# A change to a kernel

A Trainium2 kernel in Tile for eight cores. Each change is traced through the code before it is run; then its result is given, and at the end why.

## The inputs

From the reference program:

~~~python
D_MODEL = 1024
BATCH = 1
SEQ = 128
DEPTH = 2
DEC_BATCH = 1
DEC_SEQ = 512
PAST_LEN = 128
GRID_W = 64
MLA_HEADS = 8
Q_LORA = 384
KV_LORA = 256
QK_NOPE = 64
QK_ROPE = 32
V_HEAD = 64
MLA_W = MLA_HEADS * V_HEAD
SOFTMAX_SCALE = (QK_NOPE + QK_ROPE) ** -0.5
ROPE_BASE = 10000.0
Q_BLOCK = 128
CONV_W = 256
CONV_K = 31
GMLP_W = 256
GMLP_GROUPS = 4
GMLP_CHUNK = 128
POOL_W = 256
POOL_WINDOWS = (2, 4, 8, 16)
POOL_GROUPS = 4
N_BRANCH = 4
D_FF = 2816
FFN_K = 3
NORM_EPS = 1e-6
OFF_KV = Q_LORA
OFF_CONV = OFF_KV + KV_LORA + QK_ROPE
OFF_GMLP = OFF_CONV + 2 * CONV_W
OFF_POOL = OFF_GMLP + 2 * GMLP_W
OFF_GATE = OFF_POOL + POOL_W
D_IN = OFF_GATE + N_BRANCH * D_MODEL
kernel_name = "hybrid_diffusion_parallel_mla_conv_gmlp_pool_step"
~~~

The reference program's inputs, by name, type and shape, before any split over the cores:

~~~text
x_prompt: bfloat16 [1, 128, 1024]
x_sample: bfloat16 [1, 512, 1024]
cache_ckv: bfloat16 [1, 2, 128, 256]
cache_kpe: bfloat16 [1, 2, 128, 32]
c: bfloat16 [1, 1024]
c_ctx: bfloat16 [1024]
ada_w: bfloat16 [2, 1024, 6144]
ada_b: bfloat16 [2, 6144]
pre_mix_g: bfloat16 [2, 1024]
post_mix_g: bfloat16 [2, 1024]
pre_ffn_g: bfloat16 [2, 1024]
post_ffn_g: bfloat16 [2, 1024]
w_in: bfloat16 [2, 1024, 6048]
b_gate: bfloat16 [2, 4096]
q_norm_g: bfloat16 [2, 384]
w_q_b: bfloat16 [2, 384, 768]
kv_norm_g: bfloat16 [2, 256]
w_kv_b: bfloat16 [2, 256, 1024]
w_o_mla: bfloat16 [2, 512, 1024]
conv_dw: bfloat16 [2, 31, 256]
conv_dw_b: bfloat16 [2, 256]
conv_ln_g: bfloat16 [2, 256]
conv_ln_b: bfloat16 [2, 256]
w_conv_out: bfloat16 [2, 256, 1024]
gmlp_ln_g: bfloat16 [2, 256]
gmlp_ln_b: bfloat16 [2, 256]
gmlp_ws: bfloat16 [2, 4, 128, 128]
gmlp_bs: bfloat16 [2, 4, 128]
w_gmlp_out: bfloat16 [2, 256, 1024]
pool_w: bfloat16 [2, 4, 64, 64]
pool_scale: bfloat16 [2, 256]
w_pool_out: bfloat16 [2, 256, 1024]
w_out: bfloat16 [2, 1024, 1024]
ffn_up: bfloat16 [2, 1024, 5632]
ffn_dw: bfloat16 [2, 3, 5632]
ffn_dw_b: bfloat16 [2, 5632]
ffn_down: bfloat16 [2, 2816, 1024]
~~~

## The kernel

This version passes the check below. Parts that the changes do not touch are left out, as marked.

~~~python
import numpy as np
import ml_dtypes
import concourse.bass as bass
from concourse import mybir
ALL = ("core_a", "core_b", "hbm")
GROUPS = [list(range(8))]
BF = mybir.dt.bfloat16
F32 = mybir.dt.float32
AF = mybir.ActivationFunctionType
ALU = mybir.AluOpType
AX = mybir.AxisListType
EPS = 1e-6
L = 2
WKVN = 1
RINGN = 9
SCALE = 96 ** -0.5
WINDOWS = (2, 4, 8, 16)
def input_shard_spec():
    return {
        "x_sample": (None, ALL, None),
        "x_prompt": (None, ALL, None),
        "ada_w": (None, None, ALL),
        "ada_b": (None, ALL),
    }
# ... lines 25 to 56 left out
def _perm_tables():
    t = np.zeros((128, 3, 128), np.float32)
    for m in range(128):
        d = m % 32
        sw = d + 8 if (d // 8) % 2 == 0 else d - 8
        t[d, 0, m] = 1.0
        t[sw, 1, m] = 1.0
        t[m - d + sw, 2, m] = 1.0
    return t
def kernel(tc, ins, outs):
# ... lines 67 to 74 left out
    with ExitStack() as st:
# ... lines 76 to 83 left out
        def PB():
            return big.tile([128, 2, 512], F32, name="pb", tag="pb")
        def PS(shape=(128, 512), dt=F32):
            return sml.tile(list(shape), dt, name="ps", tag="ps")
        def mm(out, lhsT, rhs, start, stop):
            return nc.tensor.matmul(out, lhsT=lhsT, rhs=rhs, start=start, stop=stop)
        def chunk(shape):
            return ring.tile(shape, BF, name="chunk", tag="chunk")
        V, S, G = nc.vector, nc.scalar, nc.gpsimd
        crow = pp.tile([16, 128], BF, name="crow")
        nc.scalar.dma_start(out=crow[0:8, :], in_=ins["c"][0].rearrange("(k p) -> k p", p=128))
        eye = pp.tile([128, 128], BF, name="eye")
        nc.sync.dma_start(out=eye[:], in_=eye_d[:, :])
        nc.scalar.dma_start(out=crow[8:16, :], in_=ins["c_ctx"].rearrange("(k p) -> k p", p=128))
        xr = wk.tile([80, 1024], BF, name="xr", tag="olat")
        nc.scalar.dma_start(out=xr[0:64, :], in_=ins["x_sample"][0])
        nc.scalar.dma_start(out=xr[64:80, :], in_=ins["x_prompt"][0])
        ones = pp.tile([128, 128], BF, name="ones")
        V.memset(ones[:], 1.0)
        onesf = pp.tile([80, 128], F32, name="onesf")
        V.memset(onesf[:], 1.0)
        frac = pp.tile([128, 1], BF, name="frac")
        V.memset(frac[:], 1.0 / 1024)
        msq = [pp.tile([80, 1], F32, name=f"msq{i}") for i in range(2)]
        nhalf = pp.tile([80, 2], F32, name="nhalf")
        V.memset(nhalf[:], -0.5)
        xT = pp.tile([128, 8, 80], F32, name="xT")
        QN = pp.tile([128, 4, 2, 80], BF, name="QN")
        V.memset(QN[:], 0.0)
        QPE = pp.tile([128, 2, 8, 64], BF, name="QPE")
        V.memset(QPE[:], 0.0)
        QPP = pp.tile([128, 8, 16], BF, name="QPP")
        V.memset(QPP[:], 0.0)
        eyef = pp.tile([128, 128], F32, name="eyef")
        V.tensor_copy(eyef[:], eye[:])
        P2b = pp.tile([128, 672], BF, name="P2b")
        V.memset(P2b[:], 1.0)
        E2 = pp.tile([128, 10, 672], BF, name="E2")
# ... lines 122 to 124 left out
        def ld(out, in_):
            if lead[0] is None:
                return nc.sync.dma_start(out=out, in_=in_)
            with tc.issue_after(lead[0].ins):
                return nc.sync.dma_start(out=out, in_=in_)
        class Queue:
            def dma_start(self, out, in_):
                return ld(out, in_)
        spq = Queue()
        def load_ada(l, after=None):
            o = []
            for i in range(2):
                t = chunk([128, 4, 768])
                if after is not None and i == 0:
                    hold(t, after, G)
                d = spq.dma_start(out=t[:], in_=ins["ada_w"][l, i * 512:(i + 1) * 512].rearrange("(k p) n -> p k n", p=128))
                if after is not None and i == 0:
                    lead[0] = d
                o.append(t)
            return o
        def load_params(l, e1, e2):
            d = {}
            ab = lw.tile([6, 128], BF, name="ab", tag="ab", bufs=2)
            e1.dma_start(out=ab[:], in_=ins["ada_b"][l].rearrange("(k p) -> k p", p=128))
            d["ab"] = ab
            pr = lw.tile([39, 128], BF, name="pr", tag="pr", bufs=2)
            for nm, a, n, e in (("pre_mix_g", 0, 8, e1), ("post_mix_g", 8, 8, e2), ("pre_ffn_g", 16, 8, e2),
                                ("post_ffn_g", 24, 8, e2), ("pool_scale", 32, 2, e2),
                                ("q_norm_g", 34, 3, e2), ("kv_norm_g", 37, 2, e2)):
                e.dma_start(out=pr[a:a + n, :], in_=ins[nm][l].rearrange("(k p) -> k p", p=128))
            d["pr"] = pr
            return d
        def load_params2(l, e1, d):
            bg = lw.tile([4, 128], BF, name="bg", tag="bg", bufs=2)
# ... lines 159 to 161 left out
            cdr = lw.tile([31, 256], BF, name="cdr", tag="cdr", bufs=2)
            e1.dma_start(out=cdr[:], in_=ins["conv_dw"][l])
            d["cdr"] = cdr
            dwr = lw.tile([8, 352], BF, name="dwr", tag="dwr", bufs=2)
# ... lines 166 to 171 left out
            ws = lw.tile([80, 4, 128], BF, name="ws", tag="ws", bufs=2)
# ... lines 173 to 176 left out
            bs = lw.tile([65, 4, 64], BF, name="bs", tag="bs", bufs=2)
# ... lines 178 to 180 left out
            cx = lw.tile([128, 256], BF, name="cx", tag="cx", bufs=2)
            e1.dma_start(out=cx[:], in_=ins["cache_ckv"][0, l])
            d["cx"] = cx
            ck = lw.tile([128, 32], BF, name="ck", tag="ck", bufs=2)
            e1.dma_start(out=ck[:], in_=ins["cache_kpe"][0, l])
            d["ck"] = ck
            pw = lw.tile([128, 2, 128], BF, name="pw", tag="pw", bufs=2)
# ... lines 188 to 193 left out
        def load_bro(l, e1, d):
            br = lw.tile([80, 5, 256], BF, name="bro", tag="bro")
            for i, nm in enumerate(("conv_dw_b", "conv_ln_g", "conv_ln_b", "gmlp_ln_g", "gmlp_ln_b")):
                e1.dma_start(out=br[:, i, :], in_=ins[nm][l].partition_broadcast(80))
            d["bro"] = br
        def load_wq(l, w, after=None):
            t = wk.tile([128, 3, 768], BF, name="wqb", tag="kall")
            if after is not None:
                hold(t, after)
            d = spq.dma_start(out=t[:], in_=ins["w_q_b"][l].rearrange("(k p) n -> p k n", p=128))
            if after is not None:
                lead[0] = d
            w["qb"] = t
            t = lw.tile([128, 2, 1024], BF, name="wkv", tag="wkv", bufs=WKVN)
            spq.dma_start(out=t[:], in_=ins["w_kv_b"][l].rearrange("(k p) n -> p k n", p=128))
            w["kv"] = t
        def hold(t, src, eng=None):
            (eng or V).tensor_copy(t[0:1].rearrange("p a b -> p (a b)")[:, 0:1], src)
        def load_w(l, w, rng=range(4), after=None, eng=None):
            win = ins["w_in"][l].rearrange("(k p) n -> p k n", p=128)
            w.setdefault("in", [])
            for i in rng:
                t = chunk([128, 2, 1952])
                first = after is not None and i == rng[0]
                if first:
                    hold(t, after, eng)
                d = spq.dma_start(out=t[:], in_=win[:, 2 * i:2 * i + 2, 0:1952])
                if first:
                    lead[0] = d
                w["in"].append(t)
        def load_wg(l, w):
            win = ins["w_in"][l].rearrange("(k p) n -> p k n", p=128)
            t = chunk([128, 8, 4, 128])
            spq.dma_start(out=t[:].rearrange("p k b n -> p k (b n)"), in_=win[:, :, bass.ds(pid * 512 + 1952, 512)])
            w["g"] = t
        def alloc_dg(w, after=None):
            w["dg"] = [chunk([128, 31, 128]) for _ in range(2)]
            for t in w["dg"]:
                if after is None:
                    V.memset(t[:, 0, 0:2], 0.0)
                else:
                    hold(t, after)
        def load_w2(l, w, after=None):
            t = chunk([128, 4, 1024])
            if after is not None:
                hold(t, after)
            d = spq.dma_start(out=t[:, 0:2, :], in_=ins["w_gmlp_out"][l].rearrange("(k p) n -> p k n", p=128))
            if after is not None:
                lead[0] = d
            spq.dma_start(out=t[:, 2:4, :], in_=ins["w_pool_out"][l].rearrange("(k p) n -> p k n", p=128))
            w["cd"] = t
            t = lw.tile([128, 2, 1024], BF, name="wb", tag="wb")
            spq.dma_start(out=t[:], in_=ins["w_conv_out"][l].rearrange("(k p) n -> p k n", p=128))
            w["b"] = t
        def load_wa(l, w, after=None):
            t = chunk([128, 4, 1024])
            if after is not None:
                hold(t, after, G)
            d = spq.dma_start(out=t[:], in_=ins["w_o_mla"][l].rearrange("(k p) n -> p k n", p=128))
            if after is not None:
                lead[0] = d
            w["a"] = t
        def load_wo(l, w, after=None):
            w["out"] = []
            for i in range(2):
                t = chunk([128, 4, 1024])
                first = after is not None and i == 0
                if first:
                    hold(t, after, G)
                d = spq.dma_start(out=t[:], in_=ins["w_out"][l, i * 512:(i + 1) * 512].rearrange("(k p) n -> p k n", p=128))
                if first:
                    lead[0] = d
                w["out"].append(t)
        def load_w3(l, w):
            w["up"] = []
            for i in range(2):
                t = chunk([128, 4, 2, 352])
                fu = ins["ffn_up"][l, i * 512:(i + 1) * 512].rearrange("(k p) (g n) -> p k g n", p=128, g=2)
                for g in range(2):
                    spq.dma_start(out=t[:, :, g, :], in_=fu[:, :, g, bass.ds(pid * 352, 352)])
                w["up"].append(t)
            w["dn"] = []
        def load_dn(l, w, rng):
            fd = ins["ffn_down"][l].rearrange("(r m) n -> m r n", r=8)
            for q in rng:
                j, i = q // 2, q % 2
                m = 128 if j < 2 else 96
                t = chunk([128, 4, 1024])
                spq.dma_start(out=t[0:m], in_=fd[j * 128:j * 128 + m, 4 * i:4 * i + 4, :])
                w["dn"].append(t)
        def tr(out, in_, k):
            nc.tensor.transpose(out, in_, eye[0:k, 0:k])
        par = load_params(0, nc.sync, nc.gpsimd)
        ada = load_ada(0)
        W = {}
        load_wg(0, W)
        C = {}
        C["rope"] = pp.tile([128, 2, 80], F32, name="rope")
        nc.sync.dma_start(out=C["rope"][:], in_=rope_d[bass.ds(pid, 1)].rearrange("o p a t -> (o p) a t"))
        C["band"] = pp.tile([80, 3, 4, 80], BF, name="band")
        nc.sync.dma_start(out=C["band"][:], in_=band_d[bass.ds(pid, 1)].rearrange("o p a b t -> (o p) a b t"))
        C["perm"] = pp.tile([128, 3, 128], F32, name="perm")
        nc.sync.dma_start(out=C["perm"][:], in_=perm_d[:, :, :])
        load_params2(0, nc.sync, par)
        load_bro(0, nc.sync, par)
        csf = pp.tile([16, 128], F32, name="csf")
        S.activation(csf[:], crow[:], AF.Silu)
        csb = pp.tile([16, 2, 128], BF, name="csb")
        V.tensor_copy(csb[:, 0, :], csf[:])
        V.tensor_tensor(out=csb[:, 1, :], in0=csf[:], in1=csb[:, 0, :], op=ALU.subtract)
        ps = PS((128, 2, 16), BF)
        for i in range(2):
            tr(ps[:, i, :], csb[:, i, :], 16)
        ct = pp.tile([128, 4, 8], BF, name="ct")
        V.tensor_copy(ct[:], ps[:].rearrange("p i (s k) -> p (i s) k", s=2))
        def cols(rows, n, nm):
            out = lw.tile([128, n], F32, name=nm, tag=nm, bufs=2)
            ps = PS((128, 64), BF)
            tr(ps[:, 0:n], rows[:], n)
            V.tensor_copy(out[:], ps[:, 0:n])
            return out
        def ada_mod(l, ada, ab):
            abc = cols(ab, 6, "abc")
            ps = PS((128, 6, 4))
            for j in range(6):
                for k in range(8):
                    last[1] = mm(ps[:, j, :], ada[k // 4][:, k % 4, j * 128:(j + 1) * 128], ct[:, :, k], k == 0, k == 7)
            mine = lw.tile([128, 6, 2], F32, name="mmine", tag="mmine", bufs=2)
            V.tensor_tensor(out=mine[:], in0=ps[:, :, 0:2], in1=abc[:].unsqueeze(2).to_broadcast([128, 6, 2]), op=ALU.add)
            V.tensor_tensor(out=mine[:], in0=ps[:, :, 2:4], in1=mine[:], op=ALU.add)
            return mine
        def new_allm():
            return lw.tile([128, 8, 12], F32, name="allm", tag="allm", bufs=2)
        def ada_gather(x, allm, mine):
            x.send(allm[:], mine[:].rearrange("p a b -> p (a b)"), "repeat", "R p f -> S p R f")
        def make_mods(l, allm, pc, which=range(4)):
            mv = allm[:].rearrange("p r (j s) -> p (r j) s", s=2).rearrange("p (v k) s -> p v k s", v=6)
            o = {}
            vecs = (("A1", 1, 0, 1.0, 1.0), ("G1", 2, 8, 0.0, 0.5), ("A2", 4, 16, 1.0, 1.0), ("G2", 5, 24, 0.0, 1.0))
            for nm, v, col, add, mul in [vecs[i] for i in which]:
                t = lw.tile([128, 8, 2], F32, name="mt" + nm, tag="mt" + nm, bufs=2)
                gb = pc[:, col:col + 8].unsqueeze(2).to_broadcast([128, 8, 2])
                V.tensor_scalar(t[:], mv[:, v], add, mul, ALU.add, ALU.mult)
                V.tensor_tensor(out=t[:], in0=t[:], in1=gb, op=ALU.mult)
                o[nm] = t[:]
            o["B1"], o["B2"] = mv[:, 0], mv[:, 3]
            return o
        last = [None, None, None, None, None]
        def rstd(parts, keep=None):
            n = len(parts)
            ps = PS((128, 512))
            for i, (sq, nk, _) in enumerate(parts):
                for k in range(nk):
                    mm(ps[0:80, i:i + 1], sq[:, k, :], ones[:, 0:1], k == 0, k == nk - 1)
            ms = wk.tile([80, 2], F32, name="ms", tag="ms", bufs=2)
            rs = wk.tile([80, 2], F32, name="rs", tag="rs", bufs=2)
            for i, (_, _, inv) in enumerate(parts):
                V.tensor_scalar(ms[:, i:i + 1] if keep is None else keep, ps[0:80, i:i + 1], inv, EPS, ALU.mult, ALU.add)
            G.tensor_tensor(out=rs[:, 0:n], in0=ms[:, 0:n] if keep is None else keep, in1=nhalf[:, 0:n], op=ALU.pow)
            dgn = wk.tile([80, 2, 80], F32, name="dgn", tag="dgn", bufs=2)
            for i in range(n):
                V.tensor_scalar(dgn[:, i, :], eyef[0:80, 0:80], rs[:, i:i + 1], None, ALU.mult)
            out = PS((128, 512))
            last[2] = mm(out[:, 0:n * 80], onesf[:], dgn[:, 0:n, :].rearrange("p a t -> p (a t)"), True, True)
            return out
        def by_stream(out, in0, vec, op):
            for c, a, e in ((0, 0, 64), (1, 64, 80)):
                i_ = V.tensor_tensor(out=out[:, :, a:e], in0=in0[:, :, a:e], in1=vec[:, :, c:c + 1].to_broadcast([128, vec.shape[1], e - a]), op=op)
            return i_
        def square(src_ap, nk):
            sq = wk.tile([128, 8, 80], BF, name="sq", tag="sq", bufs=2)
            S.activation(sq[:, 0:nk, :], src_ap, AF.Square)
            return sq
        def scaled(xa, rs, B):
            h = wk.tile([128, 8, 80], BF, name="h", tag="h")
            for b in (0, 4):
                V.tensor_tensor(out=xa[:, b:b + 4], in0=xa[:, b:b + 4], in1=rs[:, 0:80].unsqueeze(1).to_broadcast([128, 4, 80]), op=ALU.mult)
                last[0] = by_stream(h[:, b:b + 4], xa[:, b:b + 4], B[:, b:b + 4], ALU.add)
            return h
        def low_part(h, xa, B):
            by_stream(xa, xa, B, ALU.add)
            hl = wk.tile([128, 8, 80], BF, name="hl", tag="mg")
            V.tensor_tensor(out=hl[:], in0=xa[:], in1=h[:], op=ALU.subtract)
            return hl
        def gained(pbs, Gt):
            sq = wk.tile([128, 8, 80], BF, name="sq", tag="sq", bufs=2)
            z = wk.tile([128, 8, 80], F32, name="xa", tag="xa")
            for b in range(2):
                y = pbs[b][:, 0, 0:320].rearrange("p (k t) -> p k t", t=80)
                S.activation(sq[:, 4 * b:4 * b + 4, :], y, AF.Square)
                by_stream(z[:, 4 * b:4 * b + 4], y, Gt[:, 4 * b:4 * b + 4], ALU.mult)
            return sq, z
        def tok(rs):
            return rs[:, 0:80].unsqueeze(1).to_broadcast([128, 4, 80])
        def post_norm_last(pbs, Gt, inv):
            sq, z = gained(pbs, Gt)
            rs = rstd([(sq, 8, inv)])
            out = wk.tile([128, 8, 80], BF, name="sq", tag="sq", bufs=2)
            for b in (0, 4):
                V.tensor_tensor(out=z[:, b:b + 4], in0=z[:, b:b + 4], in1=tok(rs), op=ALU.mult)
                V.tensor_tensor(out=out[:, b:b + 4], in0=xT[:, b:b + 4], in1=z[:, b:b + 4], op=ALU.add)
            return out
        def spread(col):
            dgn = wk.tile([80, 2, 80], F32, name="dgn", tag="dgn", bufs=2)
            V.tensor_scalar(dgn[:, 0, :], eyef[0:80, 0:80], col, None, ALU.mult)
            out = PS((128, 512))
            last[2] = mm(out[:, 0:80], onesf[:], dgn[:, 0, :], True, True)
            return out
        def post_norm(pbs, Gt, inv, A, B):
            xa = wk.tile([128, 8, 80], F32, name="xn", tag="f640", bufs=4)
            by_stream(xa, xT, A, ALU.mult)
            sq, z = gained(pbs, Gt)
            xz = wk.tile([128, 8, 80], BF, name="xz", tag="mg")
            zz = wk.tile([128, 8, 80], BF, name="sq", tag="sq", bufs=2)
            for b in (0, 4):
                V.scalar_tensor_tensor(xz[:, b:b + 4], xT[:, b:b + 4], 2.0, z[:, b:b + 4], ALU.mult, ALU.mult)
                S.activation(zz[:, b:b + 4], z[:, b:b + 4], AF.Square)
            py = PB()
            for k in range(8):
                prev = mm(py[0:80, 0, 0:1], sq[:, k, :], ones[:, 0:1], k == 0, k == 7)
            ps = PS((128, 512))
            for i, t in enumerate((xz, zz)):
                with tc.issue_after(prev.ins):
                    for k in range(8):
                        prev = mm(ps[0:80, i:i + 1], t[:, k, :], frac[:, 0:1], k == 0, k == 7)
            ms = wk.tile([80, 2], F32, name="ms", tag="ms", bufs=2)
            rs = wk.tile([80, 2], F32, name="rs", tag="rs", bufs=2)
            V.tensor_scalar(ms[:, 0:1], py[0:80, 0, 0:1], inv, EPS, ALU.mult, ALU.add)
            G.tensor_tensor(out=rs[:, 0:1], in0=ms[:, 0:1], in1=nhalf[:, 0:1], op=ALU.pow)
            r1 = spread(rs[:, 0:1])
            new = msq[1]
            msq.reverse()
            V.tensor_copy(ms[:, 1:2], ps[0:80, 0:1])
            V.tensor_scalar(new[:], ps[0:80, 1:2], rs[:, 0:1], ms[:, 1:2], ALU.mult, ALU.add)
            V.tensor_scalar(new[:], new[:], rs[:, 0:1], msq[1][:], ALU.mult, ALU.add)
            G.tensor_tensor(out=rs[:, 1:2], in0=new[:], in1=nhalf[:, 0:1], op=ALU.pow)
            za = wk.tile([128, 8, 80], F32, name="za", tag="f640", bufs=4)
            for b in (0, 4):
                by_stream(za[:, b:b + 4], z[:, b:b + 4], A[:, b:b + 4], ALU.mult)
            for b in (0, 4):
                V.tensor_tensor(out=za[:, b:b + 4], in0=za[:, b:b + 4], in1=tok(r1), op=ALU.mult)
                V.tensor_tensor(out=xa[:, b:b + 4], in0=xa[:, b:b + 4], in1=za[:, b:b + 4], op=ALU.add)
            r2 = spread(rs[:, 1:2])
            h = scaled(xa, r2, B)
            with tc.issue_after(last[0].ins):
                for b in (0, 4):
                    V.tensor_tensor(out=z[:, b:b + 4], in0=z[:, b:b + 4], in1=tok(r1), op=ALU.mult)
                    V.tensor_tensor(out=xT[:, b:b + 4], in0=xT[:, b:b + 4], in1=z[:, b:b + 4], op=ALU.add)
            return h, xa
        class Exchanges:
            def __init__(self, dsts, n):
                self.st = ExitStack()
                self.cc = self.st.enter_context(tc.collective(replica_groups=GROUPS, shared_outs=dsts, sems=n))
                self.sems = list(self.cc.sems)
                self.signal = self.cc.barrier_signals[-1]
            def send(self, dst_ap, src_ap, kind, pattern):
                return self.send_parts([(dst_ap, src_ap)], kind, pattern)
            def send_parts(self, parts, kind, pattern):
                todo = []
                for d, x in parts:
                    r = self.sems.pop(0)
                    todo.append((r, self.cc.remote_dma_broadcast_einops(d, x, remote_sem=r, **{kind: pattern}), d))
                for r, inc, d in todo:
                    self.cc.wait_inc(r, inc, acquire=[d])
            def close(self):
                assert not self.sems
                self.st.close()
        def mixing_exchanges(extra):
            o = {}
            o["hall"] = wk.tile([128, 8, 640], BF, name="hall", tag="hall")
            o["ga"] = wk.tile([128, 8, 320], BF, name="ga", tag="ga")
            o["kva"] = wk.tile([128, 8, 240], BF, name="kva", tag="kva")
            o["x"] = Exchanges([t[:] for t in extra] + [o["hall"][:], o["ga"][:], o["kva"][:], E2[:, 1:9, :]], 4 + len(extra))
            return o
        def prep_weights(W, o):
            wq = W["qb"][:].rearrange("p k (h e) -> p k h e", h=8)
            qno = lw.tile([128, 3, 8, 64], BF, name="qno", tag="qno")
            qpe = lw.tile([128, 3, 8, 32], BF, name="qpe", tag="qpe")
# ... lines 472 to 474 left out
            kT = lw.tile([128, 4, 256], BF, name="kT", tag="kT")
            ps = PS((128, 4, 256), BF)
            for h_ in range(8):
                for b in range(2):
                    tr(ps[64 * (h_ % 2):64 * (h_ % 2) + 64, h_ // 2, b * 128:(b + 1) * 128], W["kv"][:, b, h_ * 128:h_ * 128 + 64], 128)
            V.tensor_copy(kT[:], ps[:])
            o["kT"] = kT
            return o
        def build_dg(dg, LP):
            for c in range(2):
                for t in range(31):
                    o_, i_, s_ = dg[c][:, t, :], eye[:], LP["cdcol"][:, c, t:t + 1]
                    if t % 3 == 2:
                        S.activation(o_, i_, AF.Copy, scale=s_)
                    else:
                        V.tensor_scalar(o_, i_, s_, None, ALU.mult)
        def prep_params(par):
            o = {}
            ps = PS((128, 2, 32), BF)
            cd = lw.tile([128, 2, 31], F32, name="cd", tag="cd")
            for c in range(2):
                tr(ps[:, c, 0:31], par["cdr"][:, c * 128:(c + 1) * 128], 31)
            V.tensor_copy(cd[:], ps[:, :, 0:31])
            o["cdcol"] = cd
            ps = PS((128, 3, 128), BF)
            for b in range(2):
                tr(ps[:, b, :], par["cx"][:, b * 128:(b + 1) * 128], 128)
            ck4 = lw.tile([128, 4, 32], BF, name="ck4", tag="ck4")
            V.tensor_copy(ck4[:], par["ck"][:].unsqueeze(1).to_broadcast([128, 4, 32]))
            tr(ps[:, 2, :], ck4[:].rearrange("p a b -> p (a b)"), 128)
            cxT = lw.tile([128, 3, 128], BF, name="cxT", tag="cxT")
            V.tensor_copy(cxT[:], ps[:])
            o["cxT"] = cxT
            ps = PS((128, 3, 8), BF)
            dwc = lw.tile([128, 3, 8], F32, name="dwc", tag="dwc", bufs=2)
            for j in range(3):
                m = 128 if j < 2 else 96
                tr(ps[0:m, j, :], par["dwr"][:, j * 128:j * 128 + m], 8)
                V.tensor_copy(dwc[0:m, j, :], ps[0:m, j, :])
            o["dwc"] = dwc
            ps = PS((64, 2, 4, 64), BF)
            for hf in range(2):
                for g in range(4):
                    tr(ps[:, hf, g, :], par["ws"][0:64, g, hf * 64:hf * 64 + 64], 64)
            wtS = lw.tile([64, 2, 4, 64], BF, name="wtS", tag="wtS")
            V.tensor_copy(wtS[:], ps[:])
# ... lines 521 to 525 left out
            wtP = lw.tile([80, 8, 64], BF, name="wtP", tag="wtP")
            S.copy(wtP[64:80], ps[64:80].rearrange("p r g t -> p r (g t)"))
            o["wtP"] = wtP
            return o
        def layer(l, W, par, pc, mods, LP, h, xa, hooks, mx):
# ... lines 531 to 534 left out
            C = hooks["const"]
            hv = hall[:].rearrange("p r (k t) -> p r k t", t=80)
            hb = lw.tile([128, 4], F32, name="hb", tag="hb", bufs=2)
            V.tensor_scalar(hb[:], cols(par["bg"], 4, "bgc")[:], 0.5, None, ALU.mult)
            gated = [None]
            def gate_stage():
                gs = wk.tile([128, 8, 4, 80], BF, name="gs", tag="gs")
                for b in range(4):
                    pb = PB()
                    for k in range(8):
                        mm(pb[:, 0, :], W["g"][:, k, b, :], hv[:, :, k, 0:64], k == 0, k == 7)
                    for k in range(8):
                        gated[0] = mm(pb[:, 1, 0:128], W["g"][:, k, b, :], hv[:, :, k, 64:80], k == 0, k == 7)
                    S.activation(gs[:, :, b, 0:64], pb[:, 0, :].rearrange("p (r t) -> p r t", t=64), AF.Tanh, bias=hb[:, b:b + 1], scale=0.5)
                    S.activation(gs[:, :, b, 64:80], pb[:, 1, 0:128].rearrange("p (r t) -> p r t", t=16), AF.Tanh, bias=hb[:, b:b + 1], scale=0.5)
                X.send(ga[:], gs[:].rearrange("p r b t -> p r (b t)"), "rearrange", "R p S f -> S p R f")
                return ga[:].rearrange("p (b x) (j t) -> p b x j t", b=4, j=4)
# ... lines 552 to 554 left out
            def wcol(k, a, b):
                return W["in"][k // 2][:, k % 2, a:b]
# ... lines 557 to 567 left out
            kf = wk.tile([32, 80], F32, name="kf", tag="kf")
# ... lines 569 to 578 left out
            P2a = wk.tile([128, 3, 80], BF, name="P2a", tag="P2a")
            t1 = wk.tile([128, 2, 80], F32, name="t1", tag="t1")
# ... lines 581 to 585 left out
            vg = wk.tile([80, 256], F32, name="vg", tag="vg")
# ... lines 587 to 589 left out
            rsb = wk.tile([128, 2, 80], F32, name="rsb", tag="rsb")
# ... lines 591 to 596 left out
            qn = wk.tile([128, 2, 3, 80], BF, name="qn", tag="qn")
            qf = wk.tile([128, 3, 80], F32, name="qf", tag="qf")
# ... lines 599 to 606 left out
            sg = wk.tile([128, 160], F32, name="sg", tag="sg")
# ... lines 608 to 614 left out
            uT = wk.tile([128, 2, 80], F32, name="uT", tag="uT")
            gelu = S.activation(uT[:], pu[:], AF.Gelu)
            def lnorm(x, g, b, out, eng):
                bst = wk.tile([80, 6], F32, name="bst", tag="bst", bufs=2)
                bag = wk.tile([80, 4], F32, name="bag", tag="bag", bufs=2)
                V.bn_stats(bst[:], x[:])
                V.bn_aggr(bag[:, 0:2], bst[:])
                V.tensor_scalar(bag[:, 2:3], bag[:, 1:2], EPS, None, ALU.add)
                G.tensor_tensor(out=bag[:, 3:4], in0=bag[:, 2:3], in1=nhalf[:, 0:1], op=ALU.pow)
                V.tensor_scalar(x[:], x[:], bag[:, 0:1], bag[:, 3:4], ALU.subtract, ALU.mult)
                eng.tensor_tensor(out=x[:], in0=x[:], in1=par["bro"][:, g, :], op=ALU.mult)
                return eng.tensor_tensor(out=out, in0=x[:], in1=par["bro"][:, b, :], op=ALU.add)
# ... lines 627 to 630 left out
            LP = hooks["prep"]() or LP
# ... lines 632 to 648 left out
            qpf = wk.tile([128, 2, 80], F32, name="qpf", tag="qpf")
# ... lines 650 to 652 left out
            tq = wk.tile([128, 2, 2, 80], F32, name="tq", tag="tq")
# ... lines 654 to 660 left out
            qlat = wk.tile([128, 2, 8, 64], BF, name="qlat", tag="qlat")
            qlap = wk.tile([128, 2, 8, 16], BF, name="qlap", tag="qlap")
            for b in range(2):
# ... lines 664 to 667 left out
                pv4 = pb[:, :, 0:320].rearrange("p x (h t) -> p x h t", t=80)
                (V.tensor_copy if b else S.copy)(qlat[:, b].rearrange("p (x h) t -> p x h t", x=2), pv4[:, :, :, 0:64])
                V.tensor_copy(qlap[:, b].rearrange("p (x h) t -> p x h t", x=2), pv4[:, :, :, 64:80])
            kv4 = kva[:].rearrange("p r (c t) -> p r c t", c=3)
            ctok = wk.tile([128, 5, 256], BF, name="ctok", tag="ctok")
            kall = wk.tile([128, 3, 640], BF, name="kall", tag="kall")
            G.tensor_copy(kall[:, :, 0:512].rearrange("p c (r t) -> p c r t", t=64), kv4[:, :, :, 0:64].rearrange("p r c t -> p c r t"))
            S.copy(kall[:, :, 512:640].rearrange("p c (r t) -> p c r t", t=16), kv4[:, :, :, 64:80].rearrange("p r c t -> p c r t"))
            pT = wk.tile([128, 5, 512], BF, name="pT", tag="gs")
            pTp = wk.tile([128, 128], BF, name="pTp", tag="pTp")
            def scores(rb):
                pb = PB()
                st_ = wk.tile([128, 4], F32, name="sst", tag="sst", bufs=3)
                pr_ = wk.tile([128, 640], BF, name="prob", tag="prob", bufs=2)
                if rb < 4:
# ... lines 683 to 689 left out
                    n = 640
                else:
                    for b in range(2):
                        mm(pb[:, 0, 0:128], qlap[:, b].rearrange("p h t -> p (h t)"), kall[:, b, 512:640], b == 0, False)
# ... lines 694 to 702 left out
            def probT(rb, pr_, n):
                ps = PS((128, 5, 128), BF)
                for kb in range(n // 128):
                    tr(ps[:, kb, :], pr_[:, kb * 128:(kb + 1) * 128], 128)
                if rb < 4:
                    (S.copy if rb % 2 else V.tensor_copy)(pT[:, :, rb * 128:(rb + 1) * 128], ps[:])
                else:
                    V.tensor_copy(pTp[:], ps[:, 0, :])
            acc = [None]
            def branch(b, wt_, off, nk, z, eng):
# ... lines 713 to 716 left out
                mt = wk.tile([128, 8, 80], F32, name="mt", tag="f640", bufs=4)
                for x in range(2):
                    V.scalar_tensor_tensor(mt[:, 4 * x:4 * x + 4, :], gv[:, b, x], 1.0,
                                           pb[:, x, 0:320].rearrange("p (k t) -> p k t", t=80), ALU.add, ALU.mult)
                if acc[0] is None:
                    acc[0] = mt
                    return
                out = wk.tile([128, 8, 80], F32 if eng is G else BF, name="macc", tag="f640" if eng is G else "mg", bufs=4 if eng is G else None)
                for x in range(2):
                    eng.tensor_tensor(out=out[:, 4 * x:4 * x + 4], in0=acc[0][:, 4 * x:4 * x + 4], in1=mt[:, 4 * x:4 * x + 4], op=ALU.add)
                acc[0] = out
            for a, n in ((0, 4), (4, 1)):
                ps = PS((128, 4, 256), BF)
                for i in range(n):
                    for b in range(2):
                        tr(ps[:, i, b * 128:(b + 1) * 128], kall[:, b, (a + i) * 128:(a + i + 1) * 128], 128)
                V.tensor_copy(ctok[:, a:a + n, :], ps[:, 0:n, :])
            gown = wk.tile([64, 2, 256], BF, name="gown", tag="gown")
            G.tensor_copy(gown[:], E2[0:64, bass.ds(pid - half + 1, 2), 160:416])
            pown = wk.tile([80, 3, 256], BF, name="pown", tag="pown")
# ... lines 737 to 739 left out
            win = wk.tile([128, 2, 96], BF, name="cwin", tag="cwin")
            w5 = wk.tile([128, 2, 5, 46], BF, name="w5", tag="w5")
            ev = E2[:, :, 0:160].rearrange("p s (c t) -> p s c t", c=2)
            def slot(j, a, b):
                return ev[:, bass.ds(pid + j, 1), :, a:b].rearrange("p o c t -> p (o c) t")
# ... lines 745 to 750 left out
            for i in range(4):
                shifted = V.tensor_copy(w5[:, :, i, :], win[:, :, 16 * i:16 * i + 46])
            with tc.issue_after(shifted.ins):
                if not hooks["gates_first"]:
                    p0 = scores(0)
                p1 = scores(1)
            X.close()
            hall = wk.tile([128, 8, 640], BF, name="hall", tag="hall")
            aall = wk.tile([128, 3, 640], BF, name="aall", tag="kva")
            extra = hooks["extra"]()
            with tc.issue_after(copied.ins):
                X = Exchanges([t[:] for t in extra] + [hall[:], aall[:]], 5 + len(extra))
            pcf = PS((128, 2, 80))
            for c in range(2):
                for t in range(31):
                    conv = mm(pcf[:, c, :], dg[c][:, t, :], w5[:, c, :, t:t + 16], t == 0, t == 30)
            cvT = wk.tile([128, 2, 80], F32, name="cvT", tag="cvT")
            S.copy(cvT[:], pcf[:])
            probT(0, *p0)
            with tc.issue_after(shifted.ins):
                p2 = scores(2)
            gS = PS((128, 2, 2, 64))
# ... lines 773 to 782 left out
            zc = wk.tile([128, 2, 80], BF, name="zc", tag="zc")
# ... lines 784 to 795 left out
            pl = wk.tile([128, 2, 80], BF, name="pl", tag="pl")
            S.copy(pl[:], pg[:])
            zd = wk.tile([128, 2, 80], BF, name="zd", tag="zd")
            pcv = PS((80, 256))
            for c in range(2):
                nc.tensor.transpose(pcv[:, c * 128:(c + 1) * 128], cvT[:, c, :], eyef[:])
            cv = wk.tile([80, 256], F32, name="cv", tag="vg")
            V.tensor_tensor(out=cv[:], in0=pcv[:], in1=par["bro"][:, 0, :], op=ALU.add)
            lnorm(cv, 1, 2, cv[:], G)
            th = wk.tile([80, 256], F32, name="th", tag="th")
            S.activation(th[:], cv[:], AF.Tanh, scale=0.5)
            G.tensor_scalar(th[:], th[:], 0.5, 0.5, ALU.mult, ALU.add)
            cb = wk.tile([80, 256], BF, name="cb", tag="cb")
            G.tensor_tensor(out=cb[:], in0=cv[:], in1=th[:], op=ALU.mult)
# ... lines 810 to 820 left out
            olat = wk.tile([128, 2, 8, 80], BF, name="olat", tag="olat")
            for b in range(2):
                po = PB()
                for kb in range(5):
                    stat = ctok[:, kb, b * 128:(b + 1) * 128] if kb < 4 else par["cx"][:, b * 128:(b + 1) * 128]
                    mm(po[:, 0, :], stat, pT[:, kb, :], kb == 0, kb == 4)
                mm(po[:, 1, 0:128], ctok[:, 4, b * 128:(b + 1) * 128], pTp[:], True, True)
                S.copy(olat[:, b, :, 0:64], po[:, 0, :].rearrange("p (h t) -> p h t", t=64))
                V.tensor_copy(olat[:, b, :, 64:80], po[:, 1, 0:128].rearrange("p (h t) -> p h t", t=16))
            pg = PS((128, 2, 80), BF)
            for c in range(2):
                tr(pg[:, c, :], cb[:, c * 128:(c + 1) * 128], 80)
            zb = wk.tile([128, 2, 80], BF, name="zb", tag="zb")
            S.copy(zb[:], pg[:])
            branch(1, W["b"], 0, 2, zb, G)
            hooks["mod"](X)
# ... lines 837 to 840 left out
            ps = PS((128, 32), BF)
            tr(ps[:], kall[0:32, 2, 512:640], 32)
            kpo = wk.tile([128, 32], BF, name="kpo", tag="kpo")
            V.tensor_copy(kpo[:], ps[:])
            at = wk.tile([128, 4, 80], BF, name="at", tag="at")
            V.tensor_copy(at[:], pa[:])
            branch(0, W["a"], 0, 4, at, V)
            mg = acc[0]
            pbs = [PB(), PB()]
            for j in range(8):
                for k in range(8):
                    mm(pbs[j // 4][:, 0, (j % 4) * 80:(j % 4) * 80 + 80], W["out"][k // 4][:, k % 4, j * 128:(j + 1) * 128], mg[:, k, :], k == 0, k == 7)
            h2, _ = post_norm(pbs, mods["G1"], 0.25 / 1024, mods["A2"], mods["B2"])
            X.send_parts([(hall[:, :, 320 * x:320 * x + 320], h2[:, 4 * x:4 * x + 4].rearrange("p k t -> p (k t)")) for x in range(2)],
                         "repeat", "R p f -> S p R f")
            with tc.issue_after(lead[0].ins):
                nc.sync.dma_start(out=outs[2][0, l], in_=ctok[:, 4, :])
                nc.sync.dma_start(out=outs[3][0, l], in_=kpo[:])
            hooks["loads2"](h2)
            with tc.issue_after(last[0].ins), tc.issue_after(last[2].ins):
                hooks["next"]()
            hv = hall[:].rearrange("p r (k t) -> p r k t", t=80)
            def up_part(pb, j, g, ks):
                m = 128 if j < 2 else 96
                for k in ks:
                    mm(pb[0:m, 0, :], W["up"][k // 4][:, k % 4, g, j * 128:j * 128 + m], hv[:, :, k, 0:64], k == 0, k == 7)
                    last[3] = mm(pb[0:m, 1, 0:128], W["up"][k // 4][:, k % 4, g, j * 128:j * 128 + m], hv[:, :, k, 64:80], k == 0, k == 7)
            def dwconv(pb, j, g):
                m = 128 if j < 2 else 96
                u = wk.tile([128, 640], F32, name=f"u{g}", tag="f640", bufs=4)
                tap = LP["dwc"][0:m, j]
                src = pb[0:m].rearrange("p a b -> p (a b)")
                S.activation(u[0:m], src[:, 0:640], AF.Identity, bias=tap[:, 6 + g:7 + g], scale=tap[:, 3 * g + 1:3 * g + 2])
                for a, e in ((0, 512), (512, 640)):
                    V.scalar_tensor_tensor(u[0:m, a + 1:e], src[:, a:e - 1], tap[:, 3 * g:3 * g + 1], u[0:m, a + 1:e], ALU.mult, ALU.add)
                    V.scalar_tensor_tensor(u[0:m, a:e - 1], src[:, a + 1:e], tap[:, 3 * g + 2:3 * g + 3], u[0:m, a:e - 1], ALU.mult, ALU.add)
                return u
            for j in range(3):
                m = 128 if j < 2 else 96
                pbs = [PB(), PB()]
                if j == 0:
                    for ks in (range(4), range(4, 8)):
                        for g in range(2):
                            up_part(pbs[g], j, g, ks)
                    u0 = dwconv(pbs[0], j, 0)
                    S.activation(u0[0:m], u0[0:m], AF.Silu)
                else:
                    up_part(pbs[0], j, 0, range(8))
                    u0 = dwconv(pbs[0], j, 0)
                    S.activation(u0[0:m], u0[0:m], AF.Silu)
                    up_part(pbs[1], j, 1, range(8))
                u1 = dwconv(pbs[1], j, 1)
                asj = wk.tile([128, 8, 80], BF, name="asj", tag="asj", bufs=2)
                V.tensor_tensor(out=asj[0:m, :, 0:64], in0=u0[0:m, 0:512].rearrange("p (r t) -> p r t", t=64),
                                in1=u1[0:m, 0:512].rearrange("p (r t) -> p r t", t=64), op=ALU.mult)
                last[4] = V.tensor_tensor(out=asj[0:m, :, 64:80], in0=u0[0:m, 512:640].rearrange("p (r t) -> p r t", t=16),
                                in1=u1[0:m, 512:640].rearrange("p (r t) -> p r t", t=16), op=ALU.mult)
                X.send(aall[0:m, j].rearrange("p (r t) -> p r t", t=80), asj[0:m], "rearrange", "R p S f -> S p R f")
            X.close()
            hooks["loads3"](aall)
            parts = []
            if hooks.get("last"):
                xgs = [chunk([80, 8, 512]) for _ in range(2)]
                X = Exchanges([t[:] for t in xgs], 2)
            av = aall[:].rearrange("p j (r t) -> p j r t", t=80)
            pbs = [PB(), PB()]
            for j in range(3):
                m = 128 if j < 2 else 96
                for c in range(8):
                    for R in range(8):
                        mm(pbs[c // 4][:, 0, (c % 4) * 80:(c % 4) * 80 + 80], W["dn"][2 * j + R // 4][0:m, R % 4, c * 128:(c + 1) * 128],
                           av[0:m, j, R, :], j + R + c % 4 == 0, j == 2 and R == 7 and c % 4 == 3)
            if not hooks.get("last"):
                mx = mixing_exchanges([])
                nm = hooks["nextmods"]()
                return post_norm(pbs, mods["G2"], 1.0 / 1024, nm["A1"], nm["B1"]), mx
            xo = post_norm_last(pbs, mods["G2"], 1.0 / 1024)
            xb = wk.tile([80, 1024], BF, name="xr", tag="olat")
            for c in range(2):
                ps = PS((80, 512), BF)
                for k in range(4):
                    tr(ps[:, k * 128:(k + 1) * 128], xo[:, 4 * c + k, :], 128)
                (S.copy if c else V.tensor_copy)(xb[:, c * 512:(c + 1) * 512], ps[:])
                parts.append((xgs[c][:], xb[:, c * 512:(c + 1) * 512]))
            X.send_parts(parts, "repeat", "R p f -> S p R f")
            X.close()
            for c in range(2):
                nc.sync.dma_start(out=outs[1][0].rearrange("(r t) n -> t r n", r=8)[:, :, c * 512:(c + 1) * 512], in_=parts[c][0][0:64])
                nc.scalar.dma_start(out=outs[0][0].rearrange("(r t) n -> t r n", r=8)[:, :, c * 512:(c + 1) * 512], in_=parts[c][0][64:80])
        allm = new_allm()
        mx = mixing_exchanges([allm])
        ps = PS((128, 8, 80), BF)
        for k in range(8):
            tr(ps[:, k, :], xr[:, k * 128:(k + 1) * 128], 80)
        V.tensor_copy(xT[:], ps[:])
        sq0 = square(xT[:], 8)
        mine = ada_mod(0, ada, par["ab"])
        ada_gather(mx["x"], allm, mine)
        xa = wk.tile([128, 8, 80], F32, name="xa", tag="xa")
        with tc.issue_after(last[1].ins), tc.issue_after(mx["x"].cc.last_trigger.ins):
            rs0 = rstd([(sq0, 8, 1.0 / 1024)], msq[0][:])
            for b in (0, 4):
                V.tensor_tensor(out=xa[:, b:b + 4], in0=xT[:, b:b + 4], in1=tok(rs0), op=ALU.mult)
            pc = cols(par["pr"], 39, "pc")
        mods = make_mods(0, allm, pc, (0,))
        h = wk.tile([128, 8, 80], BF, name="h", tag="h")
        for b in (0, 4):
            by_stream(xa[:, b:b + 4], xa[:, b:b + 4], mods["A1"][:, b:b + 4], ALU.mult)
            last[0] = by_stream(h[:, b:b + 4], xa[:, b:b + 4], mods["B1"][:, b:b + 4], ALU.add)
        with tc.issue_after(last[0].ins):
            mods.update(make_mods(0, allm, pc, (1, 2, 3)))
        par1 = {}
        N1 = {"W": {}}
        N0 = {}
        def loads0(h, hall):
            alloc_dg(W)
            load_w(0, W, range(4), after=h[0:1, 7, 79:80])
            load_wq(0, W)
            load_w2(0, W)
            with tc.issue_after(last[0].ins), tc.issue_after(last[2].ins):
                N0.update(prep_params(par))
                build_dg(W["dg"], N0)
        def x2_0(t):
            par1.update(load_params(1, spq, spq))
            load_params2(1, spq, par1)
        def x3_0(t):
            load_wa(0, W, after=t[0:1, 1, 0:1])
            N1["ada"] = load_ada(1)
            load_wo(0, W)
            load_w3(0, W)
            load_dn(0, W, range(4))
        def loads2(h2):
            load_wq(1, N1["W"], after=h2[0:1, 7, 79:80])
            load_dn(0, W, range(4, 6))
            load_w(1, N1["W"], range(1))
            load_bro(1, spq, par1)
        def loads3(aall):
            load_w(1, N1["W"], range(1, 4), after=aall[0:1, 2, 0:1], eng=G)
            load_wg(1, N1["W"])
        def extra0():
            N1["allm"] = new_allm()
            return [N1["allm"]]
        def mod1(x):
            N1["pc"] = cols(par1["pr"], 39, "pc")
            ada_gather(x, N1["allm"], ada_mod(1, N1["ada"], par1["ab"]))
        def next1():
            N1["mods"] = make_mods(1, N1["allm"], N1["pc"])
            N1["LP"] = prep_params(par1)
        def loads1(h, hall):
            alloc_dg(N1["W"], after=h[0:1, 7, 79:80])
            load_w2(1, N1["W"], after=h[0:1, 7, 79:80])
            load_wa(1, N1["W"])
        def x1g_1(ga):
            load_wo(1, N1["W"], after=ga[0:1, 0, 0:1])
            load_w3(1, N1["W"])
            load_dn(1, N1["W"], range(6))
        nop = lambda *a: None
        (h, xa), mx = layer(0, W, par, pc, mods, None, h, xa, {"const": C, "loads": loads0, "prep": lambda: prep_weights(W, N0), "diag": nop,
                                                     "x2": x2_0, "x3": x3_0, "gates_first": True,
                                                     "mod": mod1, "loads2": loads2, "loads3": loads3, "next": next1, "nextmods": lambda: N1["mods"], "x1g": nop, "extra": extra0}, mx)
        layer(1, N1["W"], par1, N1["pc"], N1["mods"], N1["LP"], h, xa, {"const": C, "loads": loads1, "prep": lambda: prep_weights(N1["W"], N1["LP"]), "mod": nop, "diag": lambda LP: build_dg(N1["W"]["dg"], LP),
                                                                     "x2": nop, "x3": nop, "gates_first": False, "last": True,
                                                                     "loads2": nop, "loads3": nop, "next": nop, "x1g": x1g_1, "extra": lambda: []}, mx)
~~~

## The check

Each version is built for the chip and then run in the instruction-level simulator with its race detector on. The run must end, and the outputs must be finite and agree with the reference within bounds. A version can fail by a data race, a semaphore race, a deadlock, NaN or inf, wrong values, a read of memory that it has not written, or a refusal by the build. The simulator fills memory that was never written with NaN and refuses most reads of bytes that still belong to an earlier tile. Tile gives a tile its slot at its first write; tiles of one tag take their slots in the order in which the code first writes them, while other ready work may be reordered; a deadlock over slots is found when the kernel is built. The race detector takes semaphore waits and drains, with what follows from them, as order. Queue order serves between TensorE's matmuls and transposes, except in the row-tile case below; on another engine it does not order a compute instruction's write after an earlier compute instruction's read, whatever the distance. It also counts as data races, when nothing orders them, two engines on one PSUM bank and 32-partition quadrant, reads included; two matmuls from different row tiles of one tiling mode into one bank and quadrant; and two Pool instructions in which different Q7 cores both read or both write the same 16 partitions, the cores being counted from each operand's start partition. A wait on an engine's compute instruction covers its earlier compute instructions. Most reads of SBUF or PSUM bytes last written under another tensor's name are refused, padding included.

## Change 1, to the kernel above

~~~diff
--- before.py
+++ after.py
@@ -364,11 +364,13 @@
             sq = wk.tile([128, 8, 80], BF, name="sq", tag="sq", bufs=2)
             S.activation(sq[:, 0:nk, :], src_ap, AF.Square)
             return sq
+        PIECES = ((0, 2), (2, 4), (4, 8))
         def scaled(xa, rs, B):
             h = wk.tile([128, 8, 80], BF, name="h", tag="h")
-            for b in (0, 4):
-                V.tensor_tensor(out=xa[:, b:b + 4], in0=xa[:, b:b + 4], in1=rs[:, 0:80].unsqueeze(1).to_broadcast([128, 4, 80]), op=ALU.mult)
-                last[0] = by_stream(h[:, b:b + 4], xa[:, b:b + 4], B[:, b:b + 4], ALU.add)
+            for b, e in PIECES:
+                with tc.issue_after(last[0].ins) if b else ExitStack():
+                    V.tensor_tensor(out=xa[:, b:e], in0=xa[:, b:e], in1=rs[:, 0:80].unsqueeze(1).to_broadcast([128, e - b, 80]), op=ALU.mult)
+                last[0] = by_stream(h[:, b:e], xa[:, b:e], B[:, b:e], ALU.add)
             return h
         def low_part(h, xa, B):
             by_stream(xa, xa, B, ALU.add)
@@ -389,9 +391,10 @@
             sq, z = gained(pbs, Gt)
             rs = rstd([(sq, 8, inv)])
             out = wk.tile([128, 8, 80], BF, name="sq", tag="sq", bufs=2)
-            for b in (0, 4):
-                V.tensor_tensor(out=z[:, b:b + 4], in0=z[:, b:b + 4], in1=tok(rs), op=ALU.mult)
-                V.tensor_tensor(out=out[:, b:b + 4], in0=xT[:, b:b + 4], in1=z[:, b:b + 4], op=ALU.add)
+            for b in (0, 2, 4, 6):
+                with tc.issue_after(last[0].ins):
+                    V.tensor_tensor(out=z[:, b:b + 2], in0=z[:, b:b + 2], in1=rs[:, 0:80].unsqueeze(1).to_broadcast([128, 2, 80]), op=ALU.mult)
+                last[0] = V.tensor_tensor(out=out[:, b:b + 2], in0=xT[:, b:b + 2], in1=z[:, b:b + 2], op=ALU.add)
             return out
         def spread(col):
             dgn = wk.tile([80, 2, 80], F32, name="dgn", tag="dgn", bufs=2)
@@ -412,7 +415,7 @@
             for k in range(8):
                 prev = mm(py[0:80, 0, 0:1], sq[:, k, :], ones[:, 0:1], k == 0, k == 7)
             ps = PS((128, 512))
-            for i, t in enumerate((xz, zz)):
+            for i, t in ((1, zz), (0, xz)):
                 with tc.issue_after(prev.ins):
                     for k in range(8):
                         prev = mm(ps[0:80, i:i + 1], t[:, k, :], frac[:, 0:1], k == 0, k == 7)
@@ -423,16 +426,16 @@
             r1 = spread(rs[:, 0:1])
             new = msq[1]
             msq.reverse()
-            V.tensor_copy(ms[:, 1:2], ps[0:80, 0:1])
-            V.tensor_scalar(new[:], ps[0:80, 1:2], rs[:, 0:1], ms[:, 1:2], ALU.mult, ALU.add)
-            V.tensor_scalar(new[:], new[:], rs[:, 0:1], msq[1][:], ALU.mult, ALU.add)
+            V.scalar_tensor_tensor(new[:], ps[0:80, 1:2], rs[:, 0:1], ps[0:80, 0:1], ALU.mult, ALU.add)
+            upd = V.scalar_tensor_tensor(new[:], new[:], rs[:, 0:1], msq[1][:], ALU.mult, ALU.add)
             G.tensor_tensor(out=rs[:, 1:2], in0=new[:], in1=nhalf[:, 0:1], op=ALU.pow)
             za = wk.tile([128, 8, 80], F32, name="za", tag="f640", bufs=4)
             for b in (0, 4):
                 by_stream(za[:, b:b + 4], z[:, b:b + 4], A[:, b:b + 4], ALU.mult)
-            for b in (0, 4):
-                V.tensor_tensor(out=za[:, b:b + 4], in0=za[:, b:b + 4], in1=tok(r1), op=ALU.mult)
-                V.tensor_tensor(out=xa[:, b:b + 4], in0=xa[:, b:b + 4], in1=za[:, b:b + 4], op=ALU.add)
+            with tc.issue_after(upd.ins):
+                for b in (0, 4):
+                    V.tensor_tensor(out=za[:, b:b + 4], in0=za[:, b:b + 4], in1=tok(r1), op=ALU.mult)
+                    V.tensor_tensor(out=xa[:, b:b + 4], in0=xa[:, b:b + 4], in1=za[:, b:b + 4], op=ALU.add)
             r2 = spread(rs[:, 1:2])
             h = scaled(xa, r2, B)
             with tc.issue_after(last[0].ins):
@@ -759,7 +762,7 @@
             aall = wk.tile([128, 3, 640], BF, name="aall", tag="kva")
             extra = hooks["extra"]()
             with tc.issue_after(copied.ins):
-                X = Exchanges([t[:] for t in extra] + [hall[:], aall[:]], 5 + len(extra))
+                X = Exchanges([t[:] for t in extra] + [hall[:], aall[:]], 6 + len(extra))
             pcf = PS((128, 2, 80))
             for c in range(2):
                 for t in range(31):
@@ -851,7 +854,7 @@
                 for k in range(8):
                     mm(pbs[j // 4][:, 0, (j % 4) * 80:(j % 4) * 80 + 80], W["out"][k // 4][:, k % 4, j * 128:(j + 1) * 128], mg[:, k, :], k == 0, k == 7)
             h2, _ = post_norm(pbs, mods["G1"], 0.25 / 1024, mods["A2"], mods["B2"])
-            X.send_parts([(hall[:, :, 320 * x:320 * x + 320], h2[:, 4 * x:4 * x + 4].rearrange("p k t -> p (k t)")) for x in range(2)],
+            X.send_parts([(hall[:, :, 80 * a:80 * e], h2[:, a:e].rearrange("p k t -> p (k t)")) for a, e in PIECES],
                          "repeat", "R p f -> S p R f")
             with tc.issue_after(lead[0].ins):
                 nc.sync.dma_start(out=outs[2][0, l], in_=ctok[:, 4, :])
@@ -879,7 +882,7 @@
                 m = 128 if j < 2 else 96
                 pbs = [PB(), PB()]
                 if j == 0:
-                    for ks in (range(4), range(4, 8)):
+                    for ks in (range(a, e) for a, e in PIECES):
                         for g in range(2):
                             up_part(pbs[g], j, g, ks)
                     u0 = dwconv(pbs[0], j, 0)
@@ -901,7 +904,7 @@
             parts = []
             if hooks.get("last"):
                 xgs = [chunk([80, 8, 512]) for _ in range(2)]
-                X = Exchanges([t[:] for t in xgs], 2)
+                X = Exchanges([t[:] for t in xgs], 4)
             av = aall[:].rearrange("p j (r t) -> p j r t", t=80)
             pbs = [PB(), PB()]
             for j in range(3):
@@ -916,17 +919,17 @@
                 return post_norm(pbs, mods["G2"], 1.0 / 1024, nm["A1"], nm["B1"]), mx
             xo = post_norm_last(pbs, mods["G2"], 1.0 / 1024)
             xb = wk.tile([80, 1024], BF, name="xr", tag="olat")
-            for c in range(2):
-                ps = PS((80, 512), BF)
-                for k in range(4):
-                    tr(ps[:, k * 128:(k + 1) * 128], xo[:, 4 * c + k, :], 128)
-                (S.copy if c else V.tensor_copy)(xb[:, c * 512:(c + 1) * 512], ps[:])
-                parts.append((xgs[c][:], xb[:, c * 512:(c + 1) * 512]))
+            for c in range(4):
+                ps = PS((80, 256), BF)
+                for k in range(2):
+                    tr(ps[:, k * 128:(k + 1) * 128], xo[:, 2 * c + k, :], 128)
+                S.copy(xb[:, c * 256:(c + 1) * 256], ps[:])
+                parts.append((xgs[c // 2][:, :, c % 2 * 256:c % 2 * 256 + 256], xb[:, c * 256:(c + 1) * 256]))
             X.send_parts(parts, "repeat", "R p f -> S p R f")
             X.close()
             for c in range(2):
-                nc.sync.dma_start(out=outs[1][0].rearrange("(r t) n -> t r n", r=8)[:, :, c * 512:(c + 1) * 512], in_=parts[c][0][0:64])
-                nc.scalar.dma_start(out=outs[0][0].rearrange("(r t) n -> t r n", r=8)[:, :, c * 512:(c + 1) * 512], in_=parts[c][0][64:80])
+                nc.sync.dma_start(out=outs[1][0].rearrange("(r t) n -> t r n", r=8)[:, :, c * 512:(c + 1) * 512], in_=xgs[c][0:64])
+                nc.scalar.dma_start(out=outs[0][0].rearrange("(r t) n -> t r n", r=8)[:, :, c * 512:(c + 1) * 512], in_=xgs[c][64:80])
         allm = new_allm()
         mx = mixing_exchanges([allm])
         ps = PS((128, 8, 80), BF)
~~~

### Trace

1. Hunks in order.
   - `scaled`: three pieces (0:2, 2:4, 4:8) of `xa` and `h`, chained on `last[0]`.
   - `post_norm_last`: four pieces of two, chained on `last[0]`; tiles `z`, `out`.
   - `post_norm`, PE: column 1 (`zz`) of `ps` before column 0 (`xz`).
   - `post_norm`, statistics: a copy and two `tensor_scalar` become two `scalar_tensor_tensor`; `ms[:, 1:2]` is dropped.
   - `post_norm`, `za` block: put under `issue_after(upd.ins)`.
   - Exchange: `5 + len(extra)` becomes `6 + len(extra)`.
   - Send of `h2`: three parts into `hall`.
   - `up_part`: three k ranges.
   - Final exchange: 2 semaphores become 4.
   - Tail: four PSUM tiles (80, 256), four parts; output DMAs read `xgs[c]`.

2. `scaled`. Does the `with` line work on the first trip? At b=0 it enters an empty `ExitStack`, a name the kernel already uses. At b=2 and b=4 `last[0]` is the VectorE add that `by_stream` returned on the previous trip. The pieces have 2, 2 and 4 blocks, and `to_broadcast([128, e - b, 80])` matches each. All eight blocks of `h` are written. The edges point back to earlier instructions on the same engine, so they make no cycle.

3. `post_norm_last`. `last[0]` is not None there, because layer 1 has already run `scaled` for `h2`. Trips b=0, 2, 4, 6 cover all eight blocks of `z` and `out`. The second operation reads what the first wrote in `z`, a dependence Tile tracks; `issue_after` adds only issue order. No new tag appears.

4. Swapped matmul columns. The trips are i=1 with `zz`, then i=0 with `xz`. Could the start at column 0 spoil column 1 in the same bank? Column 1's group has had its k=7 by then. The Trainium skill's PSUM page says that `first_mm` clears bits and not data, so the finished sum stays. The second loop has `issue_after(prev.ins)` on the first's last matmul, so the groups do not interleave. Column 0 keeps the `xz` sum and column 1 the `zz` sum, as the consumers expect.

5. The statistics lines. The first is `V.scalar_tensor_tensor(new[:], ps[0:80, 1:2], rs[:, 0:1], ps[0:80, 0:1], ALU.mult, ALU.add)`. By the order used elsewhere in the code (`xT[...], 2.0, z[...]`), in0 is `ps[0:80, 1:2]`, the scalar is `rs[:, 0:1]` and in1 is `ps[0:80, 0:1]`. `ps` is `PS((128, 512))`, a PSUM tile: matmuls write it. So in0 and in1 are both tensor inputs from PSUM.

   Is that legal for VectorE? The skill's PSUM page says that a VectorE instruction may take at most one tensor input from PSUM; given two, the second is read as zeros with no error on the chip. Its exception for pointer scalars does not help, because in1 of this operation is a tensor and the only pointer scalar is `rs`, in SBUF. The removed code did not break the rule: `V.tensor_copy(ms[:, 1:2], ps[0:80, 0:1])` moved the column to SBUF and passed it as a pointer scalar. `ada_mod` also pairs `ps` with an SBUF tile on each instruction, and `dwconv` pairs PSUM `src` with SBUF `u`.

   The formula with in1 as zero would be new = mean(z²)·r, without the 2·mean(x·z) term. The next line would then give r²·mean(z²) + old mean square, so `rs[:, 1:2]` and `h` would be off by the cross term. The residual `xT` does not use it. Whether the builder refuses the operand pair or the simulator reads zeros is not on the printed lines.

6. The second line, `new`, `rs[:, 0:1]`, `msq[1][:]`, has two SBUF tensors starting at partition 0, so it is legal. After `msq.reverse()`, `msq[1]` is the old mean square and `new` is the other tile. Output over in0 is the same element in place. Nothing now reads `ms[:, 1:2]`.

7. `issue_after(upd.ins)`. `upd` needs `ps`, `rs[:, 0:1]` and the old `msq`; none needs the `za` or `xa` products held behind it. `r2` needs `rs[:, 1:2]`, which comes from `new`. No cycle is formed.

8. Semaphore counts. In the middle exchange, layer 0 has extra=1, so 7: `mod1` takes 1, `h2` takes 3, `aall` takes 3 (j=0, 1, 2), total 7. Layer 1 has extra=0, so 6: 3 + 3. `assert not self.sems` holds both times. In the final exchange, 4 are requested and four parts are sent.

9. The `hall` pieces are columns 0:160, 160:320 and 320:640, matching h blocks 0:2, 2:4 and 4:8 of 80 columns. Each has its own semaphore and `acquire=[d]`, and together they cover 640. `up_part` on ranges 0–1, 2–3 and 4–7 reads each after its piece; start stays at k=0 and stop at k=7. The two groups g use different `pb` tiles, and halves 0 and 1 lie in different banks, so the interleaving clears nobody's bits.

10. Tail. For c=0..3, `tr` of `xo[:, 2*c + k, :]` gives [80, 128] at k·128 in a (80, 256) BF tile. The copy goes to `xb[:, c*256:...]`, with ScalarE reading its own tile. Destinations: c=0 gives `xgs[0][:, :, 0:256]`, c=1 `xgs[0][:, :, 256:512]`, c=2 and 3 the same in `xgs[1]`. The output DMAs read the full `xgs[c]` after both acquired halves, so no byte is unwritten. `parts[c]` is no longer used as a whole tile, and the DMAs were changed to match. Space does not grow.

11. Weighing. Issue order, semaphore counts, pieces and coverage all close. One operand rule is broken for certain, on every schedule: two PSUM tensor inputs in one VectorE instruction, reached in the first `post_norm`. It is met first at the build, if the builder checks operands. Otherwise it shows as a missing cross term in `h`, a finite error, possibly modest since the term is a mean of products. The forecast is a refusal by the build, with wrong values as the next most likely outcome.

Verdict before the run: the build refuses it (chance of passing: 27 in 100).

### Result

The version was refused by the build.

~~~text
ValueError: I-1531: both tensor inputs of this Vector instruction are in PSUM, and the engine takes the second as zeros. Copy one of them to SBUF first
I-1531 was traced at kernel.py:501
~~~

## Trying a fix

Step 5 found this fault. I-1531 names its operand pair: in0 `ps[0:80, 1:2]` and in1 `ps[0:80, 0:1]`, both PSUM. The quoted kernel.py:501 is the instruction's traced location. One column can first be copied to SBUF; the freed `ms[:, 1:2]` can hold it.

~~~diff
--- before.py
+++ after.py
@@ -427,5 +427,6 @@
             new = msq[1]
             msq.reverse()
-            V.scalar_tensor_tensor(new[:], ps[0:80, 1:2], rs[:, 0:1], ps[0:80, 0:1], ALU.mult, ALU.add)
+            V.tensor_copy(ms[:, 1:2], ps[0:80, 0:1])
+            V.scalar_tensor_tensor(new[:], ps[0:80, 1:2], rs[:, 0:1], ms[:, 1:2], ALU.mult, ALU.add)
             upd = V.scalar_tensor_tensor(new[:], new[:], rs[:, 0:1], msq[1][:], ALU.mult, ALU.add)
             G.tensor_tensor(out=rs[:, 1:2], in0=new[:], in1=nhalf[:, 0:1], op=ALU.pow)
~~~

The instruction now has one PSUM tensor, `ps[0:80, 1:2]`; `ms[:, 1:2]` is written just before it and carries the cross term. No tile or slot is added, and the second statistics line already used SBUF only. The three exchange pieces and four final parts have not run yet, so a hidden fault there remains the main risk. The counts 7, 6 and 4 close, so a pass is likely. Chance of passing: 84 in 100.

The patched version passed the check.

The message itself names neither operand, and its line 501 does not match the diffs' numbering, where the instruction stands at line 429. The pair was identified by reading the code, and the run after that one instruction was mended bears it out. The run confirms that the SBUF copy ends the refusal and that the rest of the change passes along with it; no hunk was tested alone, and the patched version was not run on a chip. The patch cures the fault. It gives up the dropped copy, so the statistics lines that step 1 lists are three VectorE instructions again: a copy and two `scalar_tensor_tensor`. Copying `ps[0:80, 1:2]` instead would also leave one PSUM tensor input.

## Why change 1 failed

The rule is on the Trainium skill's page "PSUM — Partial Sum Buffer": a VectorE instruction may take at most one tensor input from PSUM, pointer scalars not counted. Before the change, `V.tensor_copy(ms[:, 1:2], ps[0:80, 0:1])` brought one column to SBUF, where the next line read it as a pointer scalar.

On a chip. The build refuses this version, so no program exists and nothing reaches a chip.

The trace in hindsight. Step 5 decided it, by pairing the two operands with the rule.

Step 11's "a refusal by the build" rested on a condition, since step 5 left the builder's behaviour open; the result settles that the builder checks the pair.

The semaphore counts recount correctly: 1 + 3 + 3 = 7 in layer 0, 3 + 3 = 6 in layer 1, and 4 in the final exchange. The patched version keeps these counts and still forms step 4's two sums in the one tile `ps`, column 1 first. Its pass agrees with step 4, though it tests all the hunks together.

To carry over. For every VectorE instruction that a change adds or alters, for example by fusing away a PSUM-to-SBUF copy, check which memory each tensor input is in: at most one may be PSUM. A pointer scalar does not count, but it does once it becomes a tensor input.
